# A change to a kernel

A Trainium2 kernel in Tile. Each change is traced through the code before it is run; then its result is given, and at the end why.

## The inputs

From the reference program:

~~~python
D_MODEL = 1024
BATCH = 1
SEQ = 1024
DEPTH = 1
DEC_BATCH = 1
DEC_SEQ = 512
PAST_LEN = 128
GRID_W = 64
N_MEM = 256
EPS = 1e-6
POOL_GROUPS = 4
POOL_GROUP_DIM = D_MODEL // 8
POOL_WIDTH = POOL_GROUPS * POOL_GROUP_DIM
POOL_WINDOWS = (2, 4, 8, 16)
N_HEADS = 8
N_KV_HEADS = 2
HEAD_DIM = 64
ATTN_WIDTH = N_HEADS * HEAD_DIM
KV_WIDTH = N_KV_HEADS * HEAD_DIM
AXIS_DIM = HEAD_DIM // 2
ROPE_THETA = 10000.0
Q_BLOCK = 128
N_X_HEADS = 4
X_HEAD_DIM = D_MODEL // 8
X_WIDTH = N_X_HEADS * X_HEAD_DIM
N_BRANCH = 3
BRANCH_WIDTH = 512
IN_WIDTHS = (POOL_WIDTH, POOL_WIDTH, ATTN_WIDTH, KV_WIDTH, KV_WIDTH, ATTN_WIDTH, X_WIDTH, X_WIDTH, N_BRANCH * D_MODEL)
IN_DIM = 2 * POOL_WIDTH + 2 * ATTN_WIDTH + 2 * KV_WIDTH + 2 * X_WIDTH + N_BRANCH * D_MODEL
kernel_name = "hybrid_pool_gqa_xattn_gated_encoder"
_drawn_inputs = setup_inputs
def setup_inputs(seed: int = 0) -> dict:
    key = jax.random.key(seed)
    ks = jax.random.split(key, 20)
    f32 = jnp.float32
    nrm = lambda k, shape, s: (jax.random.normal(k, shape, f32) * s).astype(f32)
    return {
        "x_prompt": nrm(ks[0], (BATCH, SEQ, D_MODEL), 1.0),
        "x_sample": nrm(ks[1], (DEC_BATCH, DEC_SEQ, D_MODEL), 1.0),
        "mem_prompt": nrm(ks[2], (BATCH, N_MEM, D_MODEL), 1.0),
        "mem_sample": nrm(ks[3], (DEC_BATCH, N_MEM, D_MODEL), 1.0),
        "ln_pre": 1.0 + nrm(ks[4], (D_MODEL,), 0.02),
        "ln_post": 1.0 + nrm(ks[5], (D_MODEL,), 0.02),
        "ln_mem": 1.0 + nrm(ks[6], (D_MODEL,), 0.02),
        "w_in": nrm(ks[7], (D_MODEL, IN_DIM), D_MODEL ** -0.5),
        "b_merge": nrm(ks[8], (N_BRANCH, D_MODEL), 0.01),
        "q_norm": 1.0 + nrm(ks[9], (HEAD_DIM,), 0.02),
        "k_norm": 1.0 + nrm(ks[10], (HEAD_DIM,), 0.02),
        "w_pool": nrm(ks[11], (POOL_GROUPS, POOL_GROUP_DIM, POOL_GROUP_DIM), POOL_GROUP_DIM ** -0.5),
        "pool_scale": 1.0 + nrm(ks[12], (POOL_WIDTH,), 0.1),
        "w_mem_kv": nrm(ks[13], (D_MODEL, 2 * X_WIDTH), D_MODEL ** -0.5),
        "w_branch": nrm(ks[14], (N_BRANCH, BRANCH_WIDTH, D_MODEL), BRANCH_WIDTH ** -0.5),
        "w_out": nrm(ks[15], (D_MODEL, D_MODEL), D_MODEL ** -0.5),
    }
def setup_inputs(seed=0):
    import zlib
    import numpy as np
    out = dict(_drawn_inputs(seed))
    spreads = {}
    factors = {'ln_pre': 2.683,
     'ln_post': 10.634,
     'ln_mem': 8.0,
     'b_merge': 23.477,
     'q_norm': 8.0,
     'k_norm': 8.0}
    for name, (base, spread) in spreads.items():
        noise = np.random.default_rng([zlib.crc32(name.encode()), seed]).standard_normal(out[name].shape)
        drawn = base * np.exp(spread * noise) if base else spread * noise
        out[name] = __import__('jax').numpy.asarray(drawn.astype(out[name].dtype))
    for name, factor in factors.items():
        out[name] = (out[name] * factor).astype(out[name].dtype)
    return out
~~~

## The kernel

This version passes the check below. Parts that the changes do not touch are left out, as marked.

~~~python
from contextlib import ExitStack
from functools import partial
from itertools import islice
import numpy as np
import concourse.bass as bass
import concourse.tile as tile
from concourse import mybir
from concourse._compat import with_exitstack
from concourse.masks import make_identity
F32 = mybir.dt.float32
F32R = mybir.dt.float32r
AF = mybir.ActivationFunctionType
ALU = mybir.AluOpType
AX = mybir.AxisListType
P = 128
D = 1024
KC = D // P
BLK = 512
TT = BLK // P
NH, NG, HD = 8, 2, 64
NXH, XHD, NMEM = 4, 128, 256
WINDOWS = (2, 4, 8, 16)
EPS = 1e-6
PAD = 8
OFF = dict(pool_in=0, pool_gate=512, q=1024, k=1536, v=1664, attn_gate=1792, xq=2304, x_gate=2816, merge=3328)
TILES = {}
def _name(key):
    TILES[key] = len(TILES)
for _f in ("pool_in", "pool_gate", "attn_gate", "xq", "x_gate", "q"):
# ... lines 30 to 50 left out
def encoder_kernel(ctx: ExitStack, tc, wt, xs, xts, mt, cols, rows, rope, edge, ys):
    nc = tc.nc
    v, act, pool, pe = nc.vector, nc.scalar, nc.gpsimd, nc.tensor
    const = ctx.enter_context(tc.tile_pool(name="const", bufs=1))
    sb = ctx.enter_context(tc.tile_pool(name="sb", bufs=1))
    st = ctx.enter_context(tc.tile_pool(name="st", bufs=8))
    ps = ctx.enter_context(tc.tile_pool(name="ps", bufs=1, space=bass.MemoryType.PSUM))
    dr = ctx.enter_context(tc.tile_pool(name="dr", bufs=1, space=bass.MemoryType.DRAM))
    count = [0]
    cost = [0.0]
    def nm(s):
        count[0] += 1
        return f"{s}_{count[0]}"
    def U(dt=F32, n=D):
        return sb.tile([P, D + 2 * PAD], dt, tag="u", bufs=NU, name=nm("u"))[:, :n]
    def M(dt=F32R):
        return sb.tile([P, 2048], dt, tag="med", bufs=NM, name=nm("med"))
    def HU(dt=F32):
        return sb.tile([P, BLK], dt, tag="hu", bufs=NHU, name=nm("hu"))
    def RAW():
        return sb.tile([P, D], F32, tag="raw", bufs=NRAW, name=nm("raw"))
    def A(dt=F32):
        return ps.tile([P, 1024], dt, tag="A", bufs=3, name=nm("A"))
    def B(dt=F32):
        return ps.tile([P, 512], dt, tag="B", bufs=2, name=nm("B"))
    def S(n):
        return st.tile([P, n], F32, tag=f"s{n}", bufs=3 if n == 16 else 8, name=nm("s"))
    def scratch(name, shape):
        return dr.tile(shape, F32, tag=name, bufs=1, name=name)
    def run(g):
        for _ in g:
            pass
    def weave(main, fill):
        owed = 0.0
        for more in main:
            owed += more
            while owed > 0:
                c = cost[0]
                if next(fill, fill) is fill:
                    owed = -1e30
                    break
                owed -= cost[0] - c
    def chain(*gs):
        for g in gs:
            yield from g
    def mm(out, l, r, **k):
        cost[0] += out.free_size() / 2.4
        pe.matmul(out, l, r, **k)
    def tr(out, x, i):
        cost[0] += 107 if i is ident else 56
        pe.transpose(out, x, i[:])
    def mm3(out, l, r, first, last, **k):
        mm(out, l[0], r[0], start=first, stop=False, **k)
        mm(out, l[0], r[1], start=False, stop=False, **k)
        mm(out, l[1], r[0], start=False, stop=last, **k)
    def load(out, src):
        return nc.sync.dma_start(out, src)
    colt = const.tile([P, 44], F32, name="colt")
    hbias = const.tile([P, 24], F32, name="hbias")
    ident = const.tile([P, P], F32, name="ident")
    make_identity(nc, ident)
    identr = const.tile([P, P], F32R, name="identr")
    v.tensor_copy(identr[:], ident[:])
    ones = const.tile([P, P], F32, name="ones")
    v.memset(ones[:], 1.0)
    mhalf = const.tile([P, 16], F32, name="mhalf")
    v.memset(mhalf[:], -0.5)
    ropet = const.tile([P, 2, 8, HD // 2], F32, name="ropet")
    gains = const.tile([P, 2, HD], F32, name="gains")
    edget = const.tile([P, 64], F32, name="edget")
    def late_constants():
        load(ropet[:].rearrange("p s t d -> p (s t d)"), rope)
        load(gains[:].rearrange("p i d -> p (i d)"), rows[0:1, D:D + 128].partition_broadcast(P))
        v.tensor_scalar_mul(gains[:, 0], gains[:, 0], HD ** -0.5)
        load(edget[:], edge)
    def lo_of(out, x, hi):
        v.tensor_tensor(out, x, hi.bitcast(F32), op=ALU.subtract)
    def split(hi, lo, x):
        act.activation(hi, x, AF.Copy)
        lo_of(lo, x, hi)
    def WT():
        return [sb.tile([P, D], F32R, tag=t, bufs=NW, name=nm(t)) for t in ("whi", "wlo")]
    def SUM():
        return sb.tile([P, D], F32, tag="sum", bufs=2, name=nm("sum"))
    def weights(*key, pieces=1):
        raw = RAW()
        load(raw[:], wt[TILES[key]])
        hi, lo = WT()
        with tc.high_priority(AHEAD):
            for i in range(pieces):
                s = slice(i * D // pieces, (i + 1) * D // pieces)
                split(hi[:, s], lo[:, s], raw[:, s])
        return lambda s: (hi[:, s], lo[:, s])
    def rstd_of(ss):
        pool.tensor_scalar(ss, ss, EPS, 1.0, op0=ALU.add, op1=ALU.mult)
        n = ss.free_size()
        for i in range(0, n, 4):
            j = slice(i, min(i + 4, n))
            pool.tensor_tensor(ss[:, j], ss[:, j], mhalf[:, :j.stop - i], op=ALU.pow)
    def mean_squares(sq, out):
        b = B()
        for t in range(TT):
            for i, x in enumerate(sq):
                mm(b[:, 2 * t:2 * t + 2], x[:, t * P:(t + 1) * P], ones[:, :2], start=i == 0, stop=i == len(sq) - 1)
        act.activation(out, b[:, :2 * TT].rearrange("p (t s) -> p t s", s=2)[:, :, 0], AF.Copy)
    def squares(x):
        sq, a = M(F32), HU()
        act.activation(sq[:], x, AF.Square, scale=D ** -0.5)
        v.tensor_tensor(sq[:, :D], sq[:, :D], sq[:, D:], op=ALU.add)
        v.tensor_tensor(a[:], sq[:, :BLK], sq[:, BLK:D], op=ALU.add)
        return a
    def spread(r, out=None):
        dg = U()[:, :BLK]
        shape = [P, TT, P]
        v.tensor_tensor(dg.rearrange("p (t m) -> p t m", t=TT), ident[:].unsqueeze(1).broadcast_to(shape),
                        r.unsqueeze(2).broadcast_to(shape), op=ALU.mult)
        b = B()
        cost[0] += 3 * BLK / 2.4
        mm(b[:], ones[:], dg, start=True, stop=True)
        if out is None:
            return b[:]
        with tc.high_priority(EVAC):
            act.activation(out, b[:], AF.Copy)
    def parts_of(h, c, x):
        t = M()
        tv = t[:].rearrange("p (c s n) -> p c s n", c=2, s=2)
        split(tv[:, :, 0], tv[:, :, 1], x.rearrange("p (c n) -> p c n", c=2))
        for i in range(2):
            h[c + i] = tv[:, i, 0], tv[:, i, 1]
    def long_h(xt, h):
        h += [[None] * 4 for _ in range(7)]
        xv = xt.rearrange("p (k t) -> p k t", k=KC)
        q = [[M(F32) for _ in range(2)] for _ in range(2)]
        for j in range(2):
            for i in range(2):
                load(q[i][j][:].rearrange("p (c n) -> p c n", c=4), xv[:, i * 4:i * 4 + 4, j * BLK:(j + 1) * BLK])
        yield
        r, sp, sq = S(16), [], []
        for j in range(2):
            sq.append([squares(q[i][j][:]) for i in range(2)])
            yield
        for j in range(2):
# ... lines 193 to 195 left out
            yield
            sp.append(HU())
            spread(rj, sp[j][:])
            yield
        b11, b12, b21, b22 = [[q[i][j][:, :D], q[i][j][:, D:]] for i in range(2) for j in range(2)]
        def scaled(i, j):
            for c in range(4):
                x = q[i][j][:, c * BLK:(c + 1) * BLK]
                v.scalar_tensor_tensor(x, x, colt[:, i * 4 + c:i * 4 + c + 1], sp[j][:], op0=ALU.mult, op1=ALU.mult)
        def put(k, x):
            for c in range(2):
                parts_of(h[k], 2 * c, x[c])
        def difference(out, a, b):
            for c in range(2):
                v.tensor_tensor(out[c], a[c], b[c], op=ALU.subtract)
        scaled(0, 0)
        put(0, b11)
        yield
        scaled(1, 0)
        put(1, b21)
        yield
        scaled(0, 1)
        scaled(1, 1)
        yield
        t3, t4 = (U(), U()), (U(), U())
        difference(t3, b22, b12)
        for c in range(2):
            v.tensor_tensor(b11[c], t3[c], b11[c], op=ALU.add)
        put(2, b11)
        difference(b12, b22, b11)
        put(3, b12)
        put(4, t3)
        put(5, b22)
        difference(t4, b21, b11)
        put(6, t4)
    def short_h(xt, h):
        x = [U() for _ in range(4)]
        r, sp = S(16), HU()
        for c in range(4):
            load(x[c], xt[:, c * D:(c + 1) * D])
        yield
        sums = []
        for c in range(2):
            a = RAW()
            act.activation(a[:], x[2 * c], AF.Square, scale=D ** -0.5)
            b = RAW()
            act.activation(b[:], x[2 * c + 1], AF.Square, scale=D ** -0.5)
            v.tensor_tensor(a[:], a[:], b[:], op=ALU.add)
            v.tensor_tensor(a[:, :BLK], a[:, :BLK], a[:, BLK:], op=ALU.add)
            sums.append(a)
        yield
        mean_squares(sums, r[:, :TT])
        rstd_of(r[:, :TT])
        yield
        spread(r[:, :TT], sp[:])
        yield
        for k in range(KC):
            xk = x[k // 2][:, k % 2 * BLK:(k % 2 + 1) * BLK]
            v.scalar_tensor_tensor(xk, xk, colt[:, k:k + 1], sp[:], op0=ALU.mult, op1=ALU.mult)
        h += [None] * KC
        yield
        for c in range(4):
            parts_of(h, 2 * c, x[c])
    def products(pairs, h, n, background, twins=0):
        ops, raw, sums = {}, {}, {}
        steps = [(p, j) for j in range(4) for p in range(twins)] + \
                [(p, j) for p in range(twins, len(pairs)) for j in range(4)]
        def additions(p):
            r0, r1 = raw[p]
            a11, a12, a21, a22 = r0[:, :BLK], r0[:, BLK:], r1[:, :BLK], r1[:, BLK:]
            ta, tb = (SUM(), SUM()) if p != 1 or not twins else (U()[:], U()[:])
            s2, s1, s3, s4 = ta[:, :BLK], ta[:, BLK:], tb[:, :BLK], tb[:, BLK:]
            with tc.high_priority(AHEAD):
                v.tensor_tensor(s1, a21, a22, op=ALU.add)
                v.tensor_tensor(s2, s1, a11, op=ALU.subtract)
                v.tensor_tensor(s3, a11, a21, op=ALU.subtract)
                v.tensor_tensor(s4, a12, s2, op=ALU.subtract)
            sums[p] = ta, tb
        def prepare():
            for p, j in steps:
                if j == 0:
                    raw[p] = RAW(), RAW() if p != 1 or not twins else U()
                    for r, key in zip(raw[p], pairs[p]):
                        load(r[:], wt[TILES[key]])
                if j == (1 if p < twins else 0):
                    additions(p)
                x = (raw[p][0][:], *[t[:] for t in sums[p]], raw[p][1][:, BLK:])[j] if j else raw[p][0][:]
                hi, lo = [w[:, :x.free_size()] for w in WT()]
                with tc.high_priority(AHEAD):
                    split(hi, lo, x)
                for k in range(2 if j < 3 else 1):
                    ops[p, 2 * j + k] = [w[:, k * BLK:(k + 1) * BLK] for w in (hi, lo)]
                yield
        prep = prepare()
        done = 0
        def ready(i):
            nonlocal done
            while done < i and next(prep, prep) is not prep:
                done += 1
        banks = [{} for _ in pairs]
        kept = {}
        def keep(k, b):
            kept[k] = HU()
            with tc.high_priority(EVAC):
                act.activation(kept[k][:, :n], b, AF.Copy)
        for at, (p, j) in enumerate(steps):
            take = pairs[p][2]
            def both(i, j, b, k):
                take(i, j, b, kept.pop((p, k))[:, :n])
            ready(at + LOOK)
            for i in (2 * j, 2 * j + 1)[:2 if j < 3 else 1]:
                bank = "XYXZXZX"[i]
                start = bank not in banks[p]
                if start:
                    banks[p][bank] = (A() if bank == "X" else B())[:, :n]
                b = banks[p][bank]
                w = ops.pop((p, i))
                for c in range(4):
                    s = slice(c * P, (c + 1) * P)
                    mm3(b, (w[0][:, s], w[1][:, s]), h[i][c], start and c == 0, c == 3,
                        skip_group_check=True)
                    if c == 1:
                        yield
# ... lines 319 to 328 left out
                elif i == 5:
                    both(0, 1, b, "p16")
                else:
                    take(1, 0, b, None)
                next(background, None)
                yield
    def plain(pairs, h, background, bank):
        for k0, k1, take in pairs:
            for i, key in enumerate((k0, k1)):
                w, b = weights(*key), bank(i)
                for k in range(KC):
                    mm3(b[:], w(slice(k * P, (k + 1) * P)), h[k], k == 0, k == KC - 1)
                    if k == 3:
                        next(background, None)
                        yield
                take(i, 0, b[:], None)
                next(background, None)
                yield
    def single(i):
        return B()
    def either(i):
        return (A() if i % 2 else B())[:, :BLK]
    def summed(b, s, out=None):
        if s is None and out is None:
            return b
        out = s if out is None else out
        with tc.high_priority(EVAC):
            if s is None:
                act.activation(out, b, AF.Copy)
            else:
                v.tensor_tensor(out, b, s, op=ALU.add)
        return out
    def group(g):
        T = xs[g].shape[0]
# ... lines 363 to 369 left out
        if T == 1024:
            kt = [[sb.tile([P, 1024], F32R, tag="kt", bufs=4, name=nm("kt")) for _ in range(2)] for _ in range(NG)]
            vt = sb.tile([P, 8, NG, 2, HD], F32R, tag="vt", bufs=1, name=nm("vt"))
        else:
            kt = [sb.tile([P, D], F32R, tag="sum", bufs=2, name=nm("kt")) for _ in range(NG)]
            kt = [[t[:, s * BLK:(s + 1) * BLK] for s in range(2)] for t in kt]
            vt = M()[:, :D].rearrange("p (t g s d) -> p t g s d", t=TT, g=NG, s=2)
        tasks = []
        def background():
            while True:
                for t in tasks[:2 if T == 512 else 1]:
                    if next(t, t) is t:
                        tasks.remove(t)
                yield
        def two_wide(dt=F32, n=D):
            if T == 1024:
                return [U(dt, n) for _ in range(2)]
            t = M(dt)
            return [t[:, :D], t[:, D:]]
        def wide(n=D):
            return U(n=n) if T == 1024 else M(F32)[:, :n]
        def to_scratch(field, c0):
            def take(i, j, b, s):
                x = summed(b, s, HU()[:, :n] if s is None else None)
                nc.sync.dma_start(sc[field][c0 + i][:, j * n:(j + 1) * n], x)
            return take
        def silu_of(x, out):
            with tc.high_priority(EVAC):
                t = HU()[:, :n]
                act.activation(t, x, AF.Tanh, scale=0.5)
                v.scalar_tensor_tensor(out, t, 1.0, x, op0=ALU.add, op1=ALU.mult)
        def silu_to_scratch(field, c0):
            def take(i, j, b, s):
                x = summed(b, s)
                o = HU()[:, :n]
                silu_of(x, o)
                nc.sync.dma_start(sc[field][c0 + i][:, j * n:(j + 1) * n], o)
            return take
        def gate_to_scratch(m, c0):
            def take(i, j, b, s):
                x = summed(b, s)
                o = HU()[:, :n] if s is None else s
                with tc.high_priority(EVAC):
                    act.activation(o, x, AF.Tanh, scale=0.5, bias=hbias[:, m * 8 + c0 + i:m * 8 + c0 + i + 1])
                nc.sync.dma_start(sc["merge"][m][c0 + i][:, j * n:(j + 1) * n], o)
            return take
        def room(got, k, n=D):
            if k not in got:
                while len(tasks) > (0 if T == 1024 else 2):
                    next(bg)
                got[k] = two_wide(n=n)
            return got[k]
        def kv_taker():
            got = {}
            def take(i, j, b, s):
                summed(b, s, room(got, 0)[i][:, j * n:(j + 1) * n])
                if (i, j) == (1, 0):
                    tasks.extend(kv_tail(got[0], bb, kt, vt, wide, two_wide) for bb in range(nb))
            return take
        def q_taker(qp):
            got = {}
            def take(i, j, b, s):
                summed(b, s, room(got, 0)[i][:, j * n:(j + 1) * n])
                if (i, j) == (1, 0):
                    tasks.extend(q_tail(got[0], qp, bb, sc["q"], two_wide) for bb in range(nb))
            return take
        def pool_takers(pp):
            got = {}
            def take_in(i, j, b, s):
                summed(b, s, room(got, 0, D + 2 * PAD)[i][:, PAD + j * n:PAD + (j + 1) * n])
            def take_gate(i, j, b, s):
                silu_of(summed(b, s), room(got, 1)[i][:, j * n:(j + 1) * n])
                if (i, j) == (1, 0):
                    tasks.extend(pool_tail(pp * 2 + c, got[0][c], got[1][c], T, sc["br0"], wide, two_wide) for c in range(2))
            return take_in, take_gate
        def two(f, take):
            return [((f, c), (f, c + 1), take(f, c)) for c in (0, 2)]
        def pooled(c):
            a, b = pool_takers(c // 2)
            return [(("pool_in", c), ("pool_in", c + 1), a), (("pool_gate", c), ("pool_gate", c + 1), b)]
# ... lines 450 to 456 left out
        bg = background()
        def drained(g):
            yield from g
            while tasks:
                next(bg)
                yield
# ... lines 463 to 537 left out
        raw, w = HU(), HU(F32R)
# ... lines 539 to 570 left out
    def mem_phase(mkd, mvd, others):
        raw, mh, ml = [M(F32) for _ in range(2)], [], []
# ... lines 573 to 579 left out
        for i in range(4):
            x = raw[i // 2][:, i % 2 * D:(i % 2 + 1) * D]
            hi, lo = sb.tile([P, 1024], F32R, tag="kt", bufs=4, name=nm("mh")), U(F32R)
# ... lines 583 to 594 left out
        def keys(c):
            w = ws.pop(0) if ws else weights("mk", c)
            for k in range(KC):
                mm3(b[c], w(slice(k * P, (k + 1) * P)), m[k], k == 0, k == KC - 1)
        def evacuate(c):
            t, hi, lo = HU(), HU(F32R), HU(F32R)
            with tc.high_priority(EVAC):
                v.tensor_tensor(t[:], b[c], sp[:], op=ALU.mult)
                split(hi[:], lo[:], t[:])
            for g in range(2):
                for s, x in enumerate((hi, lo)):
                    o = s * D + c * NMEM
                    nc.sync.dma_start(mkd[g][:, o:o + NMEM], x[:, g * NMEM:(g + 1) * NMEM].bitcast(F32))
# ... lines 608 to 627 left out
        for kk in range(4):
            w = weights("mv", kk)
            for i in range(2):
                k = kk * 2 + i
                for t in range(TT):
                    ts = slice(t * P, (t + 1) * P)
                    mm3(b[t], (m[k][0][:, ts], m[k][1][:, ts]), w(slice(i * 512, (i + 1) * 512)), k == 0, k == KC - 1)
            next(others, None)
            yield
        for t in range(TT):
            hi, lo = HU(F32R), HU(F32R)
            with tc.high_priority(EVAC):
                act.activation(hi[:], b[t], AF.Copy, scale=r[:, t:t + 1])
                v.scalar_tensor_tensor(lo[:], b[t], r[:, t:t + 1], hi[:].bitcast(F32), op0=ALU.mult, op1=ALU.subtract)
            for s, x in enumerate((hi, lo)):
                o = s * D + t % 2 * BLK
                nc.sync.dma_start(mvd[t // 2][:, o:o + BLK], x[:].bitcast(F32))
    def split_pair(x):
        t = M()
        tv = t[:].rearrange("p (c s n) -> p c s n", c=2, s=2)
        xv = x.rearrange("p (c n) -> p c n", c=2)
        split(tv[:, :, 0], tv[:, :, 1], xv)
        return [(tv[:, c, 0], tv[:, c, 1]) for c in range(2)]
    def from_scratch(field, bs, dt=F32):
        t = M(F32)
        for c in range(4):
            load(t[:, c * BLK:(c + 1) * BLK], field[c][:, bs])
        return t
    def attention(b, sc, kt, vt):
        bs = slice(b * BLK, (b + 1) * BLK)
        qd, gd, out = sc["q"], sc["attn_gate"], sc["br1"]
        nch = KC
        units = [(jp, hd, j) for jp in range(TT // 2) for hd in range(NH) for j in range(2)]
        state = {}
        def ahead(i):
            jp, hd, j = units[i]
            for k, x in ((3, 0), (1, 1)):
                if i == 0 or (i + k) % (2 * NH) == 0 and i + k < len(units):
                    at = 0 if i == 0 else jp + 1
                    if x == 0:
                        state["q", at] = M()
                    load(state["q", at][:, x * D:(x + 1) * D].bitcast(F32), qd[b * TT + at * 2 + x][:])
        def scores(i):
            jp, hd, j = units[i]
            g = hd // (NH // NG)
            q = state["q", jp][:, j * D + hd * P:j * D + (hd + 1) * P]
            a = A()
            for n in range(2):
                ns = slice(n * 512, n * 512 + 512)
                mm(a[:, ns], q, kt[g][0][:, ns], start=True, stop=False)
                mm(a[:, ns], q, kt[g][1][:, ns], start=False, stop=True)
            mx, sm, rc = S(1), S(1), S(1)
            with tc.high_priority(PMAX):
                v.reduce_max(mx[:], a[:], axis=AX.X, negate=True)
                p = U()
                act.activation(p, a[:], AF.Exp, bias=mx[:], accum_out=sm[:])
            v.reciprocal(rc[:], sm[:])
            pool.tensor_scalar(p, p, rc[:], 1.0, op0=ALU.mult, op1=ALU.mult)
            state[i] = p
        def turn(i):
            jp, hd, j = units[i]
            p = state.pop(i)
            if j == 0:
                state["pt", i // 2] = M()[:], M()[:]
            pv = [t.rearrange("p (c j n) -> p c j n", c=nch, j=2) for t in state["pt", i // 2]]
            tp = A()
            for c in range(nch):
                tr(tp[:, c * P:(c + 1) * P], p[:, c * P:(c + 1) * P], ident)
            tv = tp[:].rearrange("p (c n) -> p c n", c=nch)
            with tc.high_priority(PTURN):
                split(pv[0][:, :, j], pv[1][:, :, j], tv)
        def values(i):
            jp, hd, j = units[i]
            g = hd // (NH // NG)
            if j == 0:
                state["o"] = B()
            o, pts = state["o"], state["pt", i // 2]
            for c in range(j * nch // 2, (j + 1) * nch // 2):
                for s in range(2):
                    mm(o[:, :256], vt[:, c, g].rearrange("p s d -> p (s d)"), pts[s][:, c * 256:(c + 1) * 256],
                       start=(c == 0 and s == 0), stop=(c == nch - 1 and s == 1))
            if j == 0:
                return
            del state["pt", i // 2]
            gated(state, jp, hd, o, gd, out, b)
        return [(ahead, scores, turn, values, i, 2560) for i in range(len(units))]
    def pairs_of(sc, kt, vt):
        qd, gd, out = sc["q"], sc["attn_gate"], sc["br1"]
        units = [(jp, hd) for jp in range(TT // 2) for hd in range(NH)]
        state = {}
        def ahead(i):
            jp, hd = units[i]
            for k, x in ((2, 0), (1, 1)):
                if i == 0 or (i + k) % NH == 0 and i + k < len(units):
                    at = 0 if i == 0 else jp + 1
                    if x == 0:
                        state["q", at] = M()
                    load(state["q", at][:, x * D:(x + 1) * D].bitcast(F32), qd[at * 2 + x][:])
        def scores(i):
            jp, hd = units[i]
            g = hd // (NH // NG)
            a, p = A(), U()
            mx, sm, rc = S(2), S(2), S(2)
            for j in range(2):
                q, ns = state["q", jp][:, j * D + hd * P:j * D + (hd + 1) * P], slice(j * BLK, (j + 1) * BLK)
                mm(a[:, ns], q, kt[g][0], start=True, stop=False)
                mm(a[:, ns], q, kt[g][1], start=False, stop=True)
            with tc.high_priority(PMAX):
                v.reduce_max(mx[:], a[:].rearrange("p (j n) -> p j n", j=2), axis=AX.X, negate=True)
                for j in range(2):
                    ns = slice(j * BLK, (j + 1) * BLK)
                    act.activation(p[:, ns], a[:, ns], AF.Exp, bias=mx[:, j:j + 1], accum_out=sm[:, j:j + 1])
            v.reciprocal(rc[:], sm[:])
            for j in range(2):
                ns = slice(j * BLK, (j + 1) * BLK)
                pool.tensor_scalar(p[:, ns], p[:, ns], rc[:, j:j + 1], 1.0, op0=ALU.mult, op1=ALU.mult)
            state[i] = p
        def turn(i):
            p, tp, pt = state[i], A(), M()
            for c in range(4):
                for j in range(2):
                    tr(tp[:, c * 256 + j * P:c * 256 + (j + 1) * P], p[:, j * BLK + c * P:j * BLK + (c + 1) * P], ident)
            with tc.high_priority(PTURN):
                split(pt[:, :D], pt[:, D:], tp[:])
            state[i] = pt
        def values(i):
            jp, hd = units[i]
            o, pt = B(), state.pop(i)
            for c in range(4):
                for s in range(2):
                    mm(o[:, :256], vt[:, c, hd // (NH // NG)].rearrange("p s d -> p (s d)"),
                       pt[:, s * D + c * 256:s * D + (c + 1) * 256], start=(c == 0 and s == 0), stop=(c == 3 and s == 1))
            gated(state, jp, hd, o, gd, out, 0)
        return [(ahead, scores, turn, values, i, 2560) for i in range(len(units))]
    def gated(state, jp, hd, o, gd, out, b):
        r = slice((hd % 2) * 64, (hd % 2) * 64 + 64)
        c, cs = hd // 2, slice(b * BLK + jp * 256, b * BLK + jp * 256 + 256)
        if hd % 2 == 0:
            state["ot"] = HU(), HU()
            load(state["ot"][1][:, :256], gd[c][:, cs])
        ot, gt = state["ot"]
        with tc.high_priority(EVAC):
            act.activation(ot[r, :256], o[64:128, :256], AF.Copy)
            v.tensor_tensor(ot[r, :256], o[0:64, :256], ot[r, :256], op=ALU.add)
        if hd % 2:
            pool.tensor_tensor(ot[:, :256], ot[:, :256], gt[:, :256], op=ALU.mult)
            finished.append((out[c][:, cs], ot[:, :256]))
    finished = []
    def stream(units):
        n = len(units)
        for i in range(-2, n + LAG + VLAG):
            more = units[min(max(i, 0), n - 1)][5] * SHARE / 3 * (1 + (i >= n))
            late = finished[:]
            finished.clear()
            for k, lag in enumerate((-2, 0, LAG, LAG + VLAG)):
                if 0 <= i - lag < n:
                    units[i - lag][k](units[i - lag][4])
                if k > 0 and i >= 0:
                    yield more
            for out, x in late:
                nc.sync.dma_start(out, x)
        for out, x in finished:
            nc.sync.dma_start(out, x)
    def cross(b, sc, mkd, mvd):
        bs = slice(b * BLK, (b + 1) * BLK)
        xqd, gd, out = sc["xq"], sc["x_gate"], sc["br2"]
        state = {}
        def ahead(c):
            xf, xq = HU(), U(F32R)
            load(xf[:], xqd[c][:, bs])
            qh, ql = xq[:, 0:BLK], xq[:, BLK:2 * BLK]
            act.activation(qh, xf[:], AF.Copy, scale=XHD ** -0.5)
            v.scalar_tensor_tensor(ql, xf[:], XHD ** -0.5, qh.bitcast(F32), op0=ALU.mult, op1=ALU.subtract)
            if c in (0, 2):
                k, src = ("mk", mkd) if c == 0 else ("mv", mvd)
                t = M()
                load(t[:].bitcast(F32), src[:])
                state[k] = [t[:, i * D:(i + 1) * D] for i in range(2)]
            state["q", c] = qh, ql
        def scores(c):
            mk = state["mk"]
            qh, ql = state.pop(("q", c))
            a = A()
            ms_ = slice(c * NMEM, (c + 1) * NMEM)
            for t in range(TT):
                ts = slice(t * P, (t + 1) * P)
                mm3(a[:, t * 256:(t + 1) * 256], (qh[:, ts], ql[:, ts]), (mk[0][:, ms_], mk[1][:, ms_]), True, True)
            mx, sm, rc = S(4), S(4), S(4)
            v.reduce_max(mx[:], a[:].rearrange("p (t n) -> p t n", t=TT), axis=AX.X, negate=True)
            p = U()
            for t in range(TT):
                ns = slice(t * 256, t * 256 + 256)
                act.activation(p[:, ns], a[:, ns], AF.Exp, bias=mx[:, t:t + 1], accum_out=sm[:, t:t + 1])
            v.reciprocal(rc[:], sm[:])
            for t in range(TT):
                ns = slice(t * 256, t * 256 + 256)
                pool.tensor_scalar(p[:, ns], p[:, ns], rc[:, t:t + 1], 1.0, op0=ALU.mult, op1=ALU.mult)
            state[c] = p
        def turn(c):
            p = state[c]
            tp = A()
            for m in range(2):
                for t in range(TT):
                    tr(tp[:, m * 512 + t * P:m * 512 + (t + 1) * P], p[:, t * 256 + m * P:t * 256 + (m + 1) * P], ident)
            pt = M()
            split(pt[:, 0:1024], pt[:, 1024:2048], tp[:])
            state[c] = pt
        def values(c):
            pt, mv = state.pop(c), state["mv"]
            o = B()
            for m in range(2):
                s = slice(m * 512 + c * XHD, m * 512 + (c + 1) * XHD)
                mm3(o[:], (mv[0][:, s], mv[1][:, s]), (pt[:, m * 512:(m + 1) * 512], pt[:, 1024 + m * 512:1024 + (m + 1) * 512]), m == 0, m == 1)
            g = HU()
            load(g[:], gd[c][:, bs])
            with tc.high_priority(EVAC):
                v.tensor_tensor(g[:], o[:], g[:], op=ALU.mult)
            finished.append((out[c][:, bs], g[:]))
        return [(ahead, scores, turn, values, c, 3410) for c in range(NXH)]
    def branches(b, sc, merged):
        bs = slice(b * BLK, (b + 1) * BLK)
        raw, gates, acc = {}, {}, []
        order = (0, 2, 1)
        steps = [(n, d) for n in order for d in range(KC)]
        def chunk(n, c):
            if c == 0:
                raw[n] = M(F32)
            load(raw[n][:, c * BLK:(c + 1) * BLK], sc[f"br{n}"][c][:, bs])
        def gate(i):
            if i < len(steps):
                gates[i] = HU()
                load(gates[i][:], sc["merge"][steps[i][0]][steps[i][1]][:, bs])
        def rest():
            for i, (n, d) in enumerate(steps):
                if d == 0:
                    t = raw.pop(n)
                    br = split_pair(t[:, :D]) + split_pair(t[:, D:])
                gate(i + 2)
                if d >= 4 and n != order[-1]:
                    chunk(order[order.index(n) + 1], d - 4)
                yield from merge(n, d, gates.pop(i), br, acc, merged if n == order[-1] else None)
        return [partial(chunk, order[0], c) for c in range(4)] + [partial(gate, i) for i in range(2)], rest()
    def led(g, total, first):
        for i, x in enumerate(g):
            if 0 <= i - total + len(first) < len(first):
                first[i - total + len(first)]()
            yield x
    def block(g, b, sc, last, merged=None):
        bs = slice(b * BLK, (b + 1) * BLK)
        if merged is None:
            merged = []
            first, rest = branches(b, sc, merged)
            for f in first:
                f()
            yield from rest
        yield from out_phase(merged, xs[g][bs, :], ys[g][bs, :], last)
    def merge(n, d, sg, br, acc, merged):
        if not acc:
            acc += [M(F32), M(F32)]
        if d % 2 == 0:
            held[:] = [weights("branch", n, d // 2)]
        w, pj = held[0], either(d) if bare else B()
        for k in range(4):
            mm3(pj[:], w(slice((d % 2) * 512 + k * P, (d % 2) * 512 + (k + 1) * P)), br[k], k == 0, k == 3)
        yield
        at = acc[d // 4][:, (d % 4) * BLK:(d % 4 + 1) * BLK]
        with tc.high_priority(EVAC):
            o = at if n == 0 else sg[:]
            v.scalar_tensor_tensor(o, sg[:], 1.0, pj[:], op0=ALU.add, op1=ALU.mult)
        if n > 0:
            pool.tensor_tensor(at, at, sg[:], op=ALU.add)
        if merged is not None and d % 2:
            merged.extend(split_pair(acc[d // 4][:, (d % 4 - 1) * BLK:(d % 4 + 1) * BLK]))
        yield
    held = []
    def out_phase(merged, src, dst, last):
# ... lines 904 to 906 left out
        lnpost = U()
        load(lnpost, rows[0:1, 0:D].partition_broadcast(P))
        v.tensor_scalar_mul(lnpost, lnpost, 0.25)
        def finish(i):
            ss = S(2)
            v.reduce_sum(ss[:], ssq[:, 2 * i:2 * i + 2, :2], axis=AX.X)
            rstd_of(ss[:])
            with tc.high_priority(-LATER):
                for j in range(2):
                    t = 2 * i + j
                    x = U()
                    load(x, src[t * P:(t + 1) * P, :])
                    v.scalar_tensor_tensor(x, yv[i][:, j], ss[:, j:j + 1], x, op0=ALU.mult, op1=ALU.add)
                    nc.sync.dma_start(dst[t * P:(t + 1) * P, :], x)
        def evacuate(t, n, src, q):
            junk = HU()
            with tc.high_priority(EVAC):
                v.tensor_tensor(yv[t // 2][:, t % 2, n], src, lnpost[:, n], op=ALU.mult)
                act.activation(junk[:, :src.free_size()], src, AF.Square, scale=0.25 * D ** -0.5, accum_out=ssq[:, t, q:q + 1])
        for half in range(1 if last else 2):
            o = [B(), B()] if half else [a[:, i * BLK:(i + 1) * BLK] for a in (A(),) for i in range(2)]
            o += [a[:, i * BLK:(i + 1) * BLK] for a in (A(),) for i in range(2)]
            n = slice(half * BLK, half * BLK + BLK)
# ... lines 930 to 941 left out
        if last:
            av = A()[:].rearrange("p (t n) -> p t n", t=TT)
            for c in range(2):
                w = weights("out", 0, c)
                for kk in range(4):
                    k, s = c * 4 + kk, slice(kk * 256, kk * 256 + 256)
                    for t in range(TT):
                        ts = slice(t * P, (t + 1) * P)
                        mm3(av[:, t], (merged[k][0][:, ts], merged[k][1][:, ts]), w(s),
                            k == 0 and t % 2 == 0, k == KC - 1 and t % 2 == 1)
                    yield
            for t in range(TT):
# ... lines 954 to 958 left out
    def ending(merged, src, dst, yv, ssq, lnpost):
# ... lines 960 to 962 left out
        v.reduce_sum(part[:], ssq[:, :, :2], axis=AX.X)
        pool.tensor_scalar(part[:], part[:], EPS, 1.0, op0=ALU.add, op1=ALU.mult)
        for t in range(TT):
            x = U()
            load(x, src[t * P:(t + 1) * P, :])
            o = either(t)[:, :256]
            for k in range(KC):
# ... lines 970 to 973 left out
            y, ss, junk = yv[t // 2][:, t % 2], S(1), HU()
            act.activation(junk[:, :256], o, AF.Square, scale=0.25 * D ** -0.5, accum_out=ss[:])
            v.tensor_tensor(y[:, cs], o, lnpost[:, cs], op=ALU.mult)
            pool.tensor_scalar(ss[:], ss[:], part[:, t:t + 1], 1.0, op0=ALU.add, op1=ALU.mult)
            pool.tensor_tensor(ss[:], ss[:], mhalf[:, :1], op=ALU.pow)
            for n in (slice(0, 512), slice(512, D)):
                v.scalar_tensor_tensor(x[:, n], y[:, n], ss[:], x[:, n], op0=ALU.mult, op1=ALU.add)
                nc.sync.dma_start(dst[t * P:(t + 1) * P, n], x[:, n])
    act.activation(mhalf[:, :1], mhalf[:, 1:2], AF.Copy)
    mkd, mvd = [[scratch(f"{n}_{g}", [P, 2 * D]) for g in range(2)] for n in ("mk", "mv")]
    h, hs = [], []
    ops = long_h(xts[1], h)
    run(mem_phase(mkd, mvd, ops))
    run(ops)
    v.tensor_scalar_mul(hbias[:], colt[:, 16:40], 0.5)
    late_constants()
    sc, kt, vt, pairs, bg, tasks, drained = group(1)
    pre = short_h(xts[0], hs)
    run(products(pairs[:-4], h, BLK, bg, 2))
    tasks.append(islice(pre, 5))
    run(drained(products(pairs[-4:], h, BLK, bg)))
    run(pre)
    scs, kts, vts, pairs, bg, _, drained = group(0)
    run(plain(pairs[0], hs, bg, either))
    merged = []
    fill = drained(plain(pairs[1], hs, bg, single))
    units = [u for b in range(2) for u in attention(b, sc, kt, vt)]
    units += [u for b in range(2) for u in cross(b, sc, mkd[1], mvd[1])]
    units += pairs_of(scs, kts, vts) + cross(0, scs, mkd[0], mvd[0])
    bare = False
    first, rest = branches(0, sc, merged)
    fill = chain(led(fill, len(pairs[1]) * 4, first), rest)
    weave(stream(units), fill)
    bare = True
    run(fill)
    run(block(1, 0, sc, False, merged))
    run(block(1, 1, sc, False))
    run(block(0, 0, scs, True))
LAG, VLAG, SHARE, LOOK, WAIT = 2, 2, 0.66, 1, 6
AHEAD, EVAC, PMAX, PTURN, LATER = 120, 200, 150, 150, 200
NU, NM, NHU, NRAW, NW = 7, 14, 8, 3, 2
def _pack(w_in, w_mem_kv, w_branch, w_out, w_pool):
    perm = np.concatenate([np.arange(0, HD, 2), np.arange(1, HD, 2)])
    def heads(off, n):
        return np.concatenate([off + h * HD + perm for h in range(n)])
    def fm(w, off):
        return w[:, off:off + P].reshape(KC, P, P).transpose(1, 0, 2).reshape(P, D)
    def rowsof(w, k0, nk):
        return w[k0 * P:(k0 + nk) * P].reshape(nk, P, -1).transpose(1, 0, 2).reshape(P, -1)
    wt = np.zeros((len(TILES), P, D), np.float32)
    for key, i in TILES.items():
        f = key[0]
        if f in ("pool_in", "pool_gate", "attn_gate", "xq", "x_gate", "v"):
            wt[i] = fm(w_in, OFF[f] + key[1] * P)
        elif f == "merge":
            wt[i] = fm(w_in, OFF[f] + key[1] * D + key[2] * P)
        elif f == "q":
            wt[i] = fm(w_in[:, heads(OFF["q"], NH)], key[1] * P)
        elif f == "k":
            wt[i] = fm(w_in[:, heads(OFF["k"], NG)], 0)
        elif f == "branch":
            n, dp = key[1], key[2]
            w = w_branch[n][:, dp * 256:(dp + 1) * 256].reshape(4, P, 2, P)
            wt[i] = w.transpose(1, 2, 0, 3).reshape(P, D)
        elif f == "out":
            wt[i] = rowsof(w_out[:, 512 + key[1] * 256:768 + key[1] * 256], key[2] * 4, 4)
        elif f == "half":
            wt[i] = rowsof(w_out[:, key[1] * 512:(key[1] + 1) * 512], key[2] * 2, 2)
        elif f == "mk":
            wt[i] = fm(w_mem_kv, key[1] * P)
        elif f == "mv":
            wt[i] = rowsof(w_mem_kv[:, 512:], key[1] * 2, 2)
        elif f == "pool":
            wt[i, :, :512] = w_pool.transpose(1, 0, 2).reshape(P, 512)
    return wt, perm
def kernel(**inputs):
    import concourse.bacc as _bacc
    import concourse.tile as _tile
    from concourse.bass_utils import run_bass_kernel_spmd as _run
    a = {k: np.asarray(x) for k, x in inputs.items()}
    wt, perm = _pack(a["w_in"], a["w_mem_kv"], a["w_branch"], a["w_out"], a["w_pool"])
    cols = np.concatenate([a["ln_pre"].reshape(8, P).T, a["ln_mem"].reshape(8, P).T, a["b_merge"].reshape(24, P).T,
                           a["pool_scale"].reshape(4, P).T], axis=1)
    rows = np.concatenate([a["ln_post"], a["q_norm"][perm], a["k_norm"][perm]])[None]
    f = np.float32
    t = np.arange(1024)
    inv = f(10000.0) ** (-np.arange(0, 32, 2, dtype=f) / f(32))
    ang = np.concatenate([(t // 64).astype(f)[:, None] * inv, (t % 64).astype(f)[:, None] * inv], axis=-1)
    c, s = np.cos(ang), np.sin(ang)
    rope = np.stack([c, s]).reshape(2, 8, P, HD // 2).transpose(2, 0, 1, 3).reshape(P, 512)
    edge = np.ones((4, 2, 8), f)
    for g, w in enumerate(WINDOWS):
        for i in range(w // 2):
            edge[g, 0, i] = f(w) / f(i + w // 2)
# ... lines 1068 to 1070 left out
    def turned(x):
        n = x.shape[0]
        return x.T.reshape(8, P, n).transpose(1, 0, 2).reshape(P, 8 * n)
    ins = {"wt": wt, "xt_sample": turned(a["x_sample"][0]), "xt_prompt": turned(a["x_prompt"][0]),
           "mt": np.concatenate([a[k][0].T.reshape(8, P, 256).transpose(1, 0, 2) for k in ("mem_sample", "mem_prompt")], axis=2).reshape(P, 4096),
           "x_sample": a["x_sample"][0], "x_prompt": a["x_prompt"][0],
# ... lines 1077 to 1079 left out
    h = {k: nc.dram_tensor(k, x.shape, mybir.dt.from_np(x.dtype), kind="ExternalInput").ap() for k, x in ins.items()}
    y = {k: nc.dram_tensor(k, (n, D), F32, kind="ExternalOutput").ap() for k, n in (("y_sample", 512), ("y_prompt", 1024))}
# ... lines 1082 to 1088 left out
~~~

## The check

Each version is built for the chip and then run in the instruction-level simulator with its race detector on. The run must end, and the outputs must be finite and agree with the reference within bounds. A version can fail by a data race, a semaphore race, a deadlock, NaN or inf, wrong values, a read of memory that it has not written, or a refusal by the build. The simulator fills memory that was never written with NaN and refuses most reads of bytes that still belong to an earlier tile. Tile gives a tile its slot at its first write; tiles of one tag take their slots in the order in which the code first writes them, while other ready work may be reordered; a deadlock over slots is found when the kernel is built. The race detector takes semaphore waits and drains, with what follows from them, as order. Queue order serves between TensorE's matmuls and transposes, except in the row-tile case below; on another engine it does not order a compute instruction's write after an earlier compute instruction's read, whatever the distance. It also counts as data races, when nothing orders them, two engines on one PSUM bank and 32-partition quadrant, reads included; two matmuls from different row tiles of one tiling mode into one bank and quadrant; and two Pool instructions in which different Q7 cores both read or both write the same 16 partitions, the cores being counted from each operand's start partition. A wait on an engine's compute instruction covers its earlier compute instructions. Most reads of SBUF or PSUM bytes last written under another tensor's name are refused, padding included.

## Change 1, to the kernel above

~~~diff
--- before.py
+++ after.py
@@ -217,17 +217,17 @@
         scaled(0, 1)
         scaled(1, 1)
         yield
-        t3, t4 = (U(), U()), (U(), U())
-        difference(t3, b22, b12)
+        difference(b12, b22, b12)
         for c in range(2):
-            v.tensor_tensor(b11[c], t3[c], b11[c], op=ALU.add)
+            v.tensor_tensor(b11[c], b12[c], b11[c], op=ALU.add)
         put(2, b11)
-        difference(b12, b22, b11)
-        put(3, b12)
-        put(4, t3)
+        t = U(), U()
+        difference(t, b22, b11)
+        put(3, t)
+        put(4, b12)
         put(5, b22)
-        difference(t4, b21, b11)
-        put(6, t4)
+        difference(b21, b21, b11)
+        put(6, b21)
     def short_h(xt, h):
         x = [U() for _ in range(4)]
         r, sp = S(16), HU()
@@ -684,16 +684,20 @@
             v.reciprocal(rc[:], sm[:])
             pool.tensor_scalar(p, p, rc[:], 1.0, op0=ALU.mult, op1=ALU.mult)
             state[i] = p
+        def hand(i):
+            p = state[i]
+            state[i] = U(F32R)
+            act.dma_start(state[i].bitcast(F32), p)
         def turn(i):
             jp, hd, j = units[i]
             p = state.pop(i)
             if j == 0:
                 state["pt", i // 2] = M()[:], M()[:]
             pv = [t.rearrange("p (c j n) -> p c j n", c=nch, j=2) for t in state["pt", i // 2]]
-            tp = A()
+            tp = A(F32R)
             for c in range(nch):
-                tr(tp[:, c * P:(c + 1) * P], p[:, c * P:(c + 1) * P], ident)
-            tv = tp[:].rearrange("p (c n) -> p c n", c=nch)
+                tr(tp[:, c * P:(c + 1) * P], p[:, c * P:(c + 1) * P], identr)
+            tv = tp[:].bitcast(F32).rearrange("p (c n) -> p c n", c=nch)
             with tc.high_priority(PTURN):
                 split(pv[0][:, :, j], pv[1][:, :, j], tv)
         def values(i):
@@ -710,7 +714,7 @@
                 return
             del state["pt", i // 2]
             gated(state, jp, hd, o, gd, out, b)
-        return [(ahead, scores, turn, values, i, 2560) for i in range(len(units))]
+        return [(ahead, scores, turn, values, hand, i, 2560) for i in range(len(units))]
     def pairs_of(sc, kt, vt):
         qd, gd, out = sc["q"], sc["attn_gate"], sc["br1"]
         units = [(jp, hd) for jp in range(TT // 2) for hd in range(NH)]
@@ -758,7 +762,7 @@
                     mm(o[:, :256], vt[:, c, hd // (NH // NG)].rearrange("p s d -> p (s d)"),
                        pt[:, s * D + c * 256:s * D + (c + 1) * 256], start=(c == 0 and s == 0), stop=(c == 3 and s == 1))
             gated(state, jp, hd, o, gd, out, 0)
-        return [(ahead, scores, turn, values, i, 2560) for i in range(len(units))]
+        return [(ahead, scores, turn, values, None, i, 2560) for i in range(len(units))]
     def gated(state, jp, hd, o, gd, out, b):
         r = slice((hd % 2) * 64, (hd % 2) * 64 + 64)
         c, cs = hd // 2, slice(b * BLK + jp * 256, b * BLK + jp * 256 + 256)
@@ -776,13 +780,13 @@
     def stream(units):
         n = len(units)
         for i in range(-2, n + LAG + VLAG):
-            more = units[min(max(i, 0), n - 1)][5] * SHARE / 3 * (1 + (i >= n))
+            more = units[min(max(i, 0), n - 1)][6] * SHARE / 3 * (1 + (i >= n))
             late = finished[:]
             finished.clear()
-            for k, lag in enumerate((-2, 0, LAG, LAG + VLAG)):
-                if 0 <= i - lag < n:
-                    units[i - lag][k](units[i - lag][4])
-                if k > 0 and i >= 0:
+            for k, lag in enumerate((-2, 0, LAG, LAG + VLAG, 1)):
+                if 0 <= i - lag < n and units[i - lag][k]:
+                    units[i - lag][k](units[i - lag][5])
+                if 0 < k < 4 and i >= 0:
                     yield more
             for out, x in late:
                 nc.sync.dma_start(out, x)
@@ -843,7 +847,7 @@
             with tc.high_priority(EVAC):
                 v.tensor_tensor(g[:], o[:], g[:], op=ALU.mult)
             finished.append((out[c][:, bs], g[:]))
-        return [(ahead, scores, turn, values, c, 3410) for c in range(NXH)]
+        return [(ahead, scores, turn, values, None, c, 3410) for c in range(NXH)]
     def branches(b, sc, merged):
         bs = slice(b * BLK, (b + 1) * BLK)
         raw, gates, acc = {}, {}, []
@@ -1009,7 +1013,7 @@
     run(block(1, 0, sc, False, merged))
     run(block(1, 1, sc, False))
     run(block(0, 0, scs, True))
-LAG, VLAG, SHARE, LOOK, WAIT = 2, 2, 0.66, 1, 6
+LAG, VLAG, SHARE, LOOK, WAIT = 3, 2, 0.66, 1, 6
 AHEAD, EVAC, PMAX, PTURN, LATER = 120, 200, 150, 150, 200
 NU, NM, NHU, NRAW, NW = 7, 14, 8, 3, 2
 def _pack(w_in, w_mem_kv, w_branch, w_out, w_pool):
~~~

### Trace

1. Hunks in order.
 - `long_h`: `t3` and `t4` (four U tiles) go. `difference(b12, b22, b12)` and `difference(b21, b21, b11)` work in place in the `q` tiles of tag "med". `put(3, t)` reads two new U tiles, `put(4, b12)` and `put(6, b21)` read `q` tiles.
 - `attention`: `hand(i)` adds a U tile and an ACT-queue DMA from `p`. `turn` transposes F32R with `identr` into `A(F32R)`.
 - Unit tuples grow: index 4 is the hand, 5 the argument, 6 the cost, in `attention`, `pairs_of` and `cross`.
 - `stream`: fifth lag 1, None skipped, yields for k = 1..3.
 - `LAG` 2 to 3.

2. Do the values in `long_h` stay the same? The comprehension runs i outer, j inner, so b11 = q[0][0], b12 = q[0][1], b21 = q[1][0], b22 = q[1][1]. Old t3 = b22-b12; the new b12 holds it. b11 becomes b12+b11, the old sum. `put(3)` takes b22-b11, old and new. `put(4)` takes b22-b12. `put(5)` takes b22. `put(6)` takes b21-b11, and `put(1, b21)` read the old b21 earlier in program order, so Tile's write-after-read tracking covers the overwrite. An in-place elementwise op on exactly equal addresses reads each element before writing it. The algebra agrees; no value fault here.

3. Does the "med" tag still fit? `NM` = 14. `put` calls `parts_of` for c = 0, 1, and each call does `t = M()`, so each `put` takes two tiles and seven puts take 14. These stay in `h`: every pair in `products` reads `h[i][c]` for all i from 0 to 6. The four `q` tiles come on top until their last read. The `M(F32)` in `squares` is finished by then, since its result goes into the `HU` named `a`.

4. Old order by hand. After `put(0)` and `put(1)`: 4 h tiles + 4 q = 8. `put(2)`: 6 + 4 = 10. `put(3, b12)`: 8 + 4 = 12, then b12 is dead. `put(4, t3)`: 10 + 3 = 13. `put(5, b22)`: the first tile makes 11 + 3 = 14. For the second, `difference(t4, b21, b11)` needs only U slots and may run early; it kills b11 and b21, so 12 + 1. Afterwards b22 dies. `put(6, t4)` reads U tiles: 13 and 14 h tiles, no q. The count reaches 14 exactly, agreeing with the constant of the passing code.

5. New order by hand. After `put(2)`: 6 + 4 = 10. `put(3, t)` reads U: 8 + 4 = 12. The in-place `difference(b21, b21, b11)` needs no slot and may run early; b11 dies: 8 + 3. `put(4, b12)`: 10 + 3 = 13, then b12 dies: 12 held. `put(5, b22)`: 12 + 2 = 14, then b22 dies: 12 + 1 = 13. `put(6, b21)`, c = 0: h tile 13, plus q[1][0]: 14 slots held.

6. `put(6, b21)`, c = 1: `parts_of(h[6], 2, b21[1])` does `t = M()` and `split(tv[:, :, 0], tv[:, :, 1], ...)`. This is h tile 14 and the first write asks for a fifteenth place. Its source is `q[1][0][:, D:]`. Do b21's two halves sit in different tiles? No: `[q[i][j][:, :D], q[i][j][:, D:]]` are both views of one M tile, so its slot is released only after this very split reads it. The split waits for a slot that its own read would free.

7. Could another slot come free? The only other holders are the 13 h tiles. Their last readers are the matmuls of the last pairs in `products(pairs[-4:], h, BLK, bg)`. The first pair already reads `h[6][c]` for c = 0..3 in its own last step, and c = 2, 3 come from h tile 14. Can a last pair's `h[0]` read overtake that? Later pairs need A and B banks, of which there are 3 and 2, first written in code order, and each `take` of a pair depends on its accumulations. Twins interleave only two pairs. Many pairs cannot finish their h reads before the first pair's h[6] products, since the ring of banks is held by it. So no h tile is released before the blocked split runs.

8. Could `mem_phase` still be the source of relief? `run(mem_phase(...))` precedes `run(ops)`; any M it holds only shrinks the room. Some of its lines are left out, but they cannot add places above 14. The left-out lines 193 to 195 of `long_h` stand before the puts and cannot free a tile still to be read. The sample `group(1)` at T = 1024 keeps `two_wide` and `wide` on U tiles, so no M is given back there either.

9. Is the new DMA legal? `act.dma_start` is a plain SBUF-to-SBUF copy without a cast, since `state[i].bitcast(F32)` matches `p`. The Trainium skill's page on DMA names ACT as an HWDGE issuer for plain copies. The tile is written through the bitcast of its own name and read by `tr` after Tile's semaphore.

10. Transposition: output, input and identity are all F32R; `identr` is written by `v.tensor_copy(identr[:], ident[:])`. The PSUM read is bitcast to F32, 4 bytes each, 1024 columns over two banks with each 128-column piece inside one bank. Nothing stands against it in the printed lines.

11. `stream` trips: i = -2 does `ahead(0)`; i = 0 scores 0; i = 1 scores 1, then k = 4 hands unit 0; i = 3 turns unit 0 after its hand at i = 1. The last trip is i = n+4, values lag 5, index n-1. Every unit is handed before it is turned. Cross and `pairs_of` units carry None at index 4 and are skipped. Index 5 and 6 match all three returns.

12. U slots in attention: `p` of i and i-1, handed tiles of i-1, i-2, i-3, about five of 7. In cross, at p(i): xq of i+1 and i+2 with p of i-1, i-2, i-3 make five, the sixth is free. These close on the printed lines.

13. Ranking: the "med" cycle of step 6 is independent of schedule, because h tile 14 and its source need 15 places at once on every order. It is met while the kernel is built, before any simulated value. The forecast is that scheduling stops on a slot deadlock at `put(6, b21)`.

Verdict before the run: it deadlocks (chance of passing: 4 in 100).

### Result

The version deadlocked.

~~~text
DeadlockException: Deadlock detected!
Tile med_93_536 (needed by I-537, InstActivation from kernel.py::129) is waiting for a slot of tag 'med' of pool 'sb' (bufs=14); all of that tag's slots are held by med_19_137, med_67_383, med_68_386, med_74_425, med_75_428, med_82_503, med_83_506, med_86_513, med_87_516, med_88_519, med_89_522, med_90_525, med_91_528, med_92_533.
Tile raw_177_1091 (needed by I-1093, InstDMACopy from kernel.py::107) is waiting for a slot of tag 'raw' of pool 'sb' (bufs=3); all of that tag's slots are held by raw_154_944, raw_155_945, raw_176_1090.
Tile whi_158_954 (needed by I-956, InstActivation from kernel.py::129) is waiting for a slot of tag 'whi' of pool 'sb' (bufs=2); all of that tag's slots are held by whi_144_876, whi_151_925.
If the tiles on a line above must be live at the same time, raise bufs= for their tag or give some of them another tag.
  line 1086, in kernel: with _tile.TileContext(nc) as tc:
~~~

## Trying a fix

Step 6 found this fault. `med_93_536`, first written by the split I-537, is the fourteenth h tile. The holders on its line are thirteen h tiles, `med_67_383` to `med_92_533`, and the q tile `med_19_137`, held by `b21`. The raw and whi lines follow from that stall.

~~~diff
--- before.py
+++ after.py
@@ -227,6 +227,6 @@
         put(4, b12)
         put(5, b22)
-        difference(b21, b21, b11)
-        put(6, b21)
+        difference(t, b21, b11)
+        put(6, t)
     def short_h(xt, h):
         x = [U() for _ in range(4)]
~~~

The two U tiles of `t` are rewritten after `put(3, t)` has read them. `b21` and `b11` then die before `put(5, b22)` finishes, so `put(6, t)` holds thirteen and then fourteen med tiles and no q tile. Long_h still needs two U tiles, against four formerly. The values are unchanged. What remains is anything the deadlock hid: the F32R transposition of weights that were only copied, and med slots under `LAG` 3, where mv tiles live one trip longer. Chance of passing: 72 in 100.

The patched version passed the check.

The run confirms that writing the last difference into `t` removes the slot cycle. The patched version was not run on a chip. This cures the fault at its source. It gives up only the in-place write to `b21`, and the last `difference` now waits for the reads of `put(3, t)`. The run tested neither the F32R transposes in `turn` nor `LAG` 3 alone.

## Why change 1 failed

The rule comes from the code and the message: slots of a tag are fixed, and a tile's slot stays taken until its last reader has run, even when that reader is the instruction waiting for a slot or comes after it. Here the waiting copy in `split` reads `b21`, and the subtraction behind it reads `b21` last.

The earlier kernel was protected by `difference(t4, b21, b11)` into U tiles, which ended `b21` before its last parts were written.

On a chip. The build stops while the instructions are being ordered, so no program exists and nothing reaches a chip.

The trace in hindsight. The forecast was right, by the real cause. Step 6 decided it. Recounted, steps 4 and 5 hold.

One false detail is in step 8: "The sample `group(1)` at T = 1024" should be the prompt, since `y_prompt` has 1024 rows and `y_sample` 512; nothing rested on it.

Step 8 leaned on unprinted lines of `mem_phase` and `long_h`, and step 7 argued loosely that no part is freed early. The holders listed settle both. The hand DMA, the F32R transposes and `LAG` 3 stay in the patched version.

To carry over. When a change replaces a separate output tile with an in-place result in a tag filled to its `bufs`, count the slots at each first write of a tile of that tag, the last one included: if that instruction's source is itself a tile of the tag, its slot is not yet free.
